# A change to a kernel

A Trainium2 kernel in raw Bass. Each change is traced through the code before it is run; then its result is given, and at the end why.

## The inputs

From the reference program:

~~~python
D_MODEL = 1024
BATCH = 1
SEQ = 256
DEPTH = 1
N_Q_HEADS = 16
N_KV_HEADS = 2
HEAD_DIM = 64
Q_PER_KV = N_Q_HEADS // N_KV_HEADS
WINDOW = 128
BLOCK = 128
ROPE_THETA = 500000.0
ROPE_DIM = HEAD_DIM // 4
ATTN_W = N_Q_HEADS * HEAD_DIM
KV_W = N_KV_HEADS * HEAD_DIM
CONV_CH = D_MODEL
CONV_WIDTH = 31
D_FF = 2816
PLE_DIM = 256
EPS = 1e-6
NEG_INF = -1e30
SPLIT_SIZES = (ATTN_W, KV_W, KV_W, 2 * CONV_CH, 2 * D_MODEL)
D_IN = sum(SPLIT_SIZES)
N_MOD = 9
GLA_HEADS = 4
GLA_DK = D_MODEL // 2
GLA_DV = D_MODEL
GLA_HK = GLA_DK // GLA_HEADS
GLA_HV = GLA_DV // GLA_HEADS
GLA_RANK = 16
GLA_TAU = 16.0
GLA_CHUNK = 64
FOX_HEADS = 16
FOX_HD = D_MODEL // FOX_HEADS
FOX_W = FOX_HEADS * FOX_HD
Q_BLOCK = 128
SPLITS = (GLA_DK, GLA_DK, GLA_DV, GLA_RANK, GLA_DV, FOX_W, FOX_W, FOX_W, FOX_HEADS, D_MODEL, D_MODEL)
IN_COLS = 2 * GLA_DK + 2 * GLA_DV + GLA_RANK + 3 * FOX_W + FOX_HEADS + 2 * D_MODEL
_drawn_inputs = setup_inputs
def setup_inputs(seed=0):
    out = dict(first_inputs(seed))
    for name, value in second_inputs(seed + 1).items():
        if name != "x":
            out[name + "_2"] = value
    return out
def setup_inputs(seed=0):
    import zlib
    import numpy as np
    out = dict(_drawn_inputs(seed))
    spreads = {}
    factors = {'mix_norm': 2.753,
     'q_norm': 8.0,
     'k_norm': 8.0,
     'sinks': 32.934,
     'dw_b': 4.133,
     'conv_ln_g': 3.019,
     'conv_ln_b': 8.0,
     'ffn2_norm': 3.12,
     'ple_gate_norm': 42.515,
     'g_post_2': 12.546,
     'b_a_2': 6.257,
     'b_f_2': 64.0,
     'g_gla_2': 29.6,
     'ple_norm': 6.191,
     'w_pb_2': 4.959}
    for name, (base, spread) in spreads.items():
        noise = np.random.default_rng([zlib.crc32(name.encode()), seed]).standard_normal(out[name].shape)
        drawn = base * np.exp(spread * noise) if base else spread * noise
        out[name] = __import__('jax').numpy.asarray(drawn.astype(out[name].dtype))
    for name, factor in factors.items():
        out[name] = (out[name] * factor).astype(out[name].dtype)
    return out
~~~

## The kernel

This version passes the check below. Parts that the changes do not touch are left out, as marked.

~~~python
from contextlib import ExitStack
import concourse.bass as bass
from concourse import mybir
F32 = mybir.dt.float32
F32R = mybir.dt.float32r
BF16 = mybir.dt.bfloat16
I32 = mybir.dt.int32
ALU = mybir.AluOpType
ACT = mybir.ActivationFunctionType
AX = mybir.AxisListType.X
P = 128
S = 256
T = S // P
D = 1024
KC = D // P
FF = 2816
FC = FF // P
HALF = 256
UPB = FF // HALF
UNIT = 1024
RING = 8
# ... lines 22 to 26 left out
HD = 64
GH = 4
# ... lines 29 to 96 left out
def two_blocks(nc, A, consts, out):
    ctx = ExitStack()
    with ctx:
        at = [nc.sbuf_base + 31 & ~31]
        def place(name, shape, dt=F32, base=None):
            size = 1
            for n in shape[1:]:
                size *= n
            size *= 2 if dt == BF16 else 4
            if base is None:
                base = at[0]
                at[0] += size + 31 & ~31
            return nc.alloc_sbuf_tensor_at(name, shape, dt, offset=base), base, base + (size + 31 & ~31)
        def keep(name, shape, dt=F32):
            return place(name, shape, dt)[0]
        raw, RAW0, e = place("raw", [P, RING, UNIT])
        w_lo, _, _ = place("w_lo", [P, RING, UNIT], F32R, RAW0)
        w_hi = keep("w_hi", [P, RING, UNIT], F32R)
        x = keep("x", [P, T, D])
        a_hi = keep("a_hi", [P, KC, S], F32R)
        a_lo = keep("a_lo", [P, KC, S], F32R)
        b_hi, B0, _ = place("b_hi", [P, KC, S], F32R)
        b_lo = keep("b_lo", [P, KC, S], F32R)
        m_hi, _, _ = place("m_hi", [P, D], F32R, B0)
        m_lo, _, _ = place("m_lo", [P, D], F32R, B0 + 8192)
        GT, GT0, _ = place("GT", [P, 3, D])
# ... lines 123 to 125 left out
        maskD = keep("maskD", [P, P], BF16)
        par = keep("par", [P, KC, NROW])
        csil = keep("csil", [P, KC])
        gain0 = keep("gain0", [P, KC])
        modA = keep("modA", [P, 3, KC])
        modB = keep("modB", [P, 3, KC])
        gq, GQ0, _ = place("gq", [P, HD])
        scaled_ident, _, _ = place("scaled_ident", [P, P], F32, GQ0)
        gk = keep("gk", [P, HD])
        sinkb = keep("sinkb", [P, NH])
# ... lines 136 to 145 stand in the diff
        nsink = keep("nsink", [P, NH])
        epsb = keep("epsb", [P, 3])
        half_ss = keep("half_ss", [P, 2])
        first_half = keep("first_half", [P, 4])
        root_bias = keep("root_bias", [P, 4])
        kd, KD0, _ = place("kd", [P, GH * S])
        shift, _, _ = place("shift", [P, KC, P], F32, KD0)
        junk, _, _ = place("junk", [P, D], F32, B0 + 12288)
        ys, _, _ = place("ys", [P, 2, 512], F32, KD0)
        ys_lo, _, _ = place("ys_lo", [P, 2, 512], F32R, KD0)
        at[0] += (RAW0 - at[0]) % 256
        ARENA2 = at[0]
        ada, ADA0, _ = place("ada", [P, 3, D])
        acc_m, ACC0, _ = place("acc_m", [P, 2, D])
        brow, BROW0, _ = place("brow", [1, D])
        ft, _, e = place("ft", [P, T, NFT], F32, GT0 + 4 * D)
        ft_lo, _, _ = place("ft_lo", [P, T, NFT], F32R, GT0 + 4 * D)
        ft_hi, _, e = place("ft_hi", [P, T, NFT], F32R, e)
        fw, _, e = place("fw", [96, NFT], F32, e)
        fws, _, e = place("fws", [96, NFT], F32R, e)
        assert e <= GT0 + 12 * D
        spec, _, _ = place("spec", [P, 2, 3, 512], F32, ADA0)
        fi, _, e = place("fi", [P, 3, S], F32, ACC0)
        fi_lo, _, _ = place("fi_lo", [P, 3, S], F32R, ACC0)
        fi_hi, _, e = place("fi_hi", [P, 3, S], F32R, e)
        ytmp, _, e = place("ytmp", [P, 512], F32, e)
        assert e <= BROW0
        ysq, _, _ = place("ysq", [P, 2, 512], F32, ACC0)
        y3, _, _ = place("y3", [M3 + 1, 2, 512], F32, BROW0)
        y3_lo, _, _ = place("y3_lo", [M3 + 1, 2, 512], F32R, BROW0)
        ARENA = at[0] + (RAW0 - at[0]) % 256
        hid_hi, _, e = place("hid_hi", [P, FC, S], F32R, ARENA)
        hid_raw, HR0, _ = place("hid_raw", [P, FC * S], F32, e)
        hid_lo, _, e = place("hid_lo", [P, FC, S], F32R, HR0)
        HB = e
        h, _, _ = place("h", [P, T, D], F32, HB)
        sg, _, e = place("sg", [P, 2, T, HALF], F32, HB)
        hid, _, e = place("hid", [P, 2, T, P], F32, e)
        turned_even, _, END = place("turned_even", [P, 4, 2, P], F32, e)
        turned_odd, _, _ = place("turned_odd", [P, 4, 2, P], F32, KD0)
        assert END <= nc.sbuf_usable_end, (END, nc.sbuf_usable_end)
        prow, _, e = place("prow", [NROW, D], F32, ARENA)
        grow8, _, _ = place("grow8", [KC, P], F32, e)
        csg, _, e = place("csg", [P, 2, T, HALF], F32, ARENA)
        cub, _, e = place("cub", [P, 2, T, HALF], F32, e)
# ... lines 191 to 197 left out
        wraw, _, v = place("wraw", [96, D], F32, U1)
        wst, _, v = place("wst", [96, D], F32R, v)
        assert v <= e
        qkv, Q0, e = place("qkv", [P, T, 1280], F32, e)
        gates, _, e = place("gates", [P, T, 2 * D], F32, e)
        lns, _, e = place("lns", [P, 16], F32, e)
        assert e <= END, (e, END)
        qT, _, _ = place("qT", [P, KC, S], F32, ARENA)
        cf, _, _ = place("cf", [P, KC, S], F32, ARENA)
        qsq, _, e = place("qsq", [P, T, 18, HD], F32, B0)
        rope, _, e = place("rope", [P, T, 4, 18, 8], F32, e)
        assert e <= GT0
        pr, _, e = place("pr", [P, 2, 512], F32, B0)
        pt, _, e = place("pt", [P, 2, 512], F32, e)
        kTz, _, e = place("kTz", [P, 2, 2, S], F32, e)
        kdup, _, e = place("kdup", [P, T, 2, 2, HD], F32, e)
        qs, _, e = place("qs", [P, T, NH], F32, e)
        nqs, _, e = place("nqs", [P, T, NH], F32, e)
        assert e <= GT0
        emb, _, e = place("emb", [P, T, D], F32, ARENA)
        grow, _, _ = place("grow", [P, D], F32, B0 + 4096)
        pin, _, _ = place("pin", [P, T, 256], F32, B0 + 12288)
        va, _, e = place("va", [P, T, D], F32, ARENA2)
        ra, _, e = place("ra", [P, T, D], F32, e)
        gates2, _, _ = place("gates2", [P, T, 2 * D], F32, ARENA2)
        qa, QA0, e = place("qa", [P, GH, S], F32, e)
        ka, _, e = place("ka", [P, GH, S], F32, e)
        ggla, _, e = place("ggla", [P, D], F32, e)
        bc, _, e = place("bc", [P, GH, S], F32, e)
        AT, _, e = place("AT", [P, 3, GH, P], F32, e)
        qb, _, e = place("qb", [AUG, NH, S], F32, e)
        kb, _, e = place("kb", [AUG, NH, S], F32, e)
        vb, _, e = place("vb", [P, T, D], F32, e)
        ga_ss, _, e = place("ga_ss", [P, 5, 8], F32, e)
        assert e <= nc.sbuf_usable_end
        glam, _, _ = place("glam", [P, NGLA, P], F32, GT0)
        zt, _, _ = place("zt", [P, T, 512], F32, B0)
        ya, _, e = place("ya", [P, GH, S], F32, B0 + 4096)
        la, _, e = place("la", [P, GH, S], F32, e)
        assert e <= GT0
        dd, _, e = place("dd", [P, 2, 512], F32, B0)
        gtmp, _, e = place("gtmp", [P, 512], F32, e)
        qk, _, e = place("qk", [P, GH * S], F32, e)
        lf, _, e = place("lf", [P, 3, T, NH], F32, B0 + 12288)
        Frow, _, e = place("Frow", [NH, 2, S], F32, e)
        smT, _, e = place("smT", [32, S], F32, e)
        assert e <= GT0
        pr2, _, e = place("pr2", [P, 2, 512], F32, QA0)
        pt2, _, e = place("pt2", [P, 2, 512], F32, e)
        oat, _, e = place("oat", [P, T, D], F32, e)
        ps = ctx.enter_context(nc.psum_tensor("ps", [P, 8, 512], F32))
        def acc(t, s):
            return ps[:, 2 * t + s, :]
# ... lines 251 to 261 left out
        def behind(t):
            return ps[:, 4 + 2 * t:6 + 2 * t, :].rearrange("p b n -> p (b n)")
# ... lines 264 to 267 left out
        def sem(name):
            if name not in sems:
                sems[name] = ctx.enter_context(nc.semaphore(name))
            return sems[name]
# ... lines 272 to 292 left out
        def ffn_units(wgu, wdn):
            up = [cols_units(wgu, j * HALF, 2 * HALF, FF + j * HALF) for j in range(UPB)]
            return up[0], row_units(wdn)
        ffn = [None] * 4
        ffn[0] = ffn_units(A["ffn1_wgu"][0], A["ffn1_wdown"][0])
# ... lines 298 to 310 left out
        ffn[1] = ffn_units(A["ffn2_wgu"][0], A["ffn2_wdown"][0])
        u_pp = row_units(A["ple_proj"][0])
        u_pg = row_units(A["ple_gate_w"][0])
        ffn[2] = ffn_units(A["w_gu1_2"][0], A["w_dn1_2"][0])
# ... lines 315 to 321 left out
        units.append(([v[:, :, 2048:2064], v[:, :, 6160:6176]], KC, 32))
# ... lines 323 to 325 left out
        u_pa = row_units(A["w_pa_2"][0])
        u_pb = row_units(A["w_pb_2"][0])
        u_wo2 = row_units(A["w_out_2"][0])
# ... lines 329 to 358 stand in the diff
            def __init__(self, part):
                self.part, self.at = part, 0
            def to(self, n):
                while self.at < min(n + LEAD, NU):
                    self.part(self.at)
                    self.at += 1
        NORM = {"f0": 0, "mix": 1, "f1": 2, "gate": 3, "f2": 4, "mix2": 5, "f3": 6}
        TURN = {"f0": 0, "mix": 1, "att": 2, "merge": 3, "f1": 4, "gate": 5, "f2": 6, "mix2": 7, "oa": 8, "att2": 9, "merge2": 10, "f3": 11}
        ONE_ROW = ["conv_ln_g", "conv_ln_b", "mix_norm", "ffn2_norm", "ple_gate_norm", "c_2"]
        MADE = {"merge": 0, "f2": 1, "mix2": 2, "oa": 3, "merge2": 4, "f3": 5}
# ... lines 369 to 376 left out
        FFN = ["f0", "f1", "f2", "f3"]
# ... lines 378 to 385 left out
        def pss_at(key, t, half=1):
            return {"f2": 2, "mix2": 6}[key] + 2 * t + half + 1 if key != "f3" else 10 + t + 1
        def ss_at(key, t, half=1):
# ... lines 389 to 393 left out
        def turn_to(key, t, c, n=1):
# ... lines 395 to 416 left out
        GROUPS = [(0, 4 * i, 4, 1) for i in range(4)] + [(1, 2 * i, 2, 2) for i in range(8)]
# ... lines 418 to 421 left out
        def score_bank(i):
            n, h0, nh, nk = GROUPS[i]
            return ps[:, 4, :].rearrange("p (h b k) -> p h b k", h=nh, b=nk)
        def mask_of(i, first):
            n, h0, nh, nk = GROUPS[i]
            blocks_ = const[:, C_W:C_D + P].rearrange("p (b k) -> p b k", k=P)
            blocks_ = blocks_[:, 2:3, :] if nk == 1 else blocks_[:, 0::2, :] if first else blocks_[:, 1:3, :]
            return blocks_.unsqueeze(1).to_broadcast([P, nh, nk, P])
# ... lines 430 to 435 left out
        def sink_masked_at(i):
            return sink_exps(i - 1) - 1
        @block.sync
# ... lines 439 to 449 stand in the diff
                    sp.dma_start(dst[:, :, 0:n // 2], src[0]).then_inc(landed[land_at[u]], 16)
                    sp.dma_start(dst[:, :, n // 2:n], src[1]).then_inc(landed[land_at[u]], 16)
            def gather_hidden(f, m, part, parts):
                n = min(2, UPB - 2 * m)
                if part == 0:
                    sp.wait_ge(sem("blocks_turned"), f * UPB + min(2 * m + 2, UPB))
                dst = gathered(m).rearrange("p (i b n) -> p i b n", i=4, b=n)
                for k in range(16 // parts * part, 16 // parts * (part + 1)):
                    i, q = k // 4, k % 4
                    sp.dma_start(dst[32 * q:32 * q + 32, i], turned(m)[32 * i:32 * i + 32, q, 0:n]).then_inc(sem(f"gathered{m % 2}"), 16)
# ... lines 460 to 471 left out
            for i in range(XQ):
                c = slice(i * XW, (i + 1) * XW)
                sp.dma_start(x[:, :, c], xs[:, :, c]).then_inc(sem(f"x_landed{i}"), 16)
# ... lines 475 to 482 left out
                    sp.wait_ge(sem("x_ready"), 25 + 2 * t + n)
# ... lines 484 to 486 left out
        def _(pool):
# ... lines 488 to 494 left out
            def tile_hi(key):
                g = MODS[key]
                for c, n in ((0, 1), (1, 1), (2, 2), (4, 2), (6, 2)):
                    pool.wait_ge(sem("shifted"), KC * T * g + c + n)
                    pool.tensor_copy(a_hi[:, c:c + n, 0:P], shift[:, c:c + n, :]).then_inc(sem("first_hi" if c == 0 else "act_hi"), 1)
# ... lines 500 to 541 left out
            for g in range(1, 3):
                pool.wait_ge(used, u_ap + 3 * g)
                pool.dma_start(GT[:, g, :], A["g_post_2"][0, g].partition_broadcast(P)).then_inc(sem("gpost_landed"), 16)
            for i in range(3):
                pool.wait_ge(used, u_cp + 2 * i)
                load_ada(ADA_F + i, ADA_F + i + 1)
            load_brow(1)
            pool.wait_ge(used, u_wo)
# ... lines 550 to 554 left out
            tile_hi("f2")
            load_ada(2 * ADA_F + 3, 3 * ADA_F)
            tile_hi("mix2")
            pool.wait_ge(sem("x_ready"), 20)
# ... lines 559 to 564 left out
            pool.dma_start(kb[HD:HD + 1, :, :], Frow[:, 1, :]).then_inc(sem("F_landed"), 16)
            tile_hi("f3")
        @block.scalar
        def _(act):
# ... lines 569 to 575 stand in the diff
                if tables[0] >= 1:
                    act.wait_ge(sem("table_used"), tables[0])
                tables[0] += 1
                act.activation(epsb[:, 1:2], epsb[:, 0:1], f).then_inc(sem("table_used"), 1)
            def square_root(key, dst, src, scale):
                act.activation(dst, src, ACT.Sqrt, scale=0.25 * scale, bias=epsb[:, 0:1]).then_inc(sem("sqrt_ready"), 1)
            def post_tile(key, t):
                act.activation(junk[:, :], wide(t), ACT.Square, accum_out=pss[:, t:t + 1]).then_inc(sem("pss_ready"), 1)
                act.wait_ge(sem("pss_ready"), pss_at(key, t))
                square_root(f"{key}_post{t}", rt[:, 1, t:t + 1], pss[:, t:t + 1], 1.0 / D)
            def post_squares(t, half):
                of = first_half[:, t:t + 1] if half == 0 else pss[:, t:t + 1]
                act.activation(junk[:, 512 * half:512 * half + 512], acc(t, half), ACT.Square, accum_out=of).then_inc(sem("pss_ready"), 1)
            def norm_squares(key, t):
                for half in range(2):
                    c = slice(512 * half, 512 * (half + 1))
                    of = first_half[:, 2 + t:3 + t] if half == 0 else ss[:, t:t + 1]
                    act.wait_ge(sem("x_ready"), 4 * (NORM[key] - 1) + 2 * t + half + 1)
                    act.activation(h[:, t, c], x[:, t, c], ACT.Square, accum_out=of).then_inc(sem("ss_ready"), 1)
            def biased_root(key, src, t, bias, count):
                act.wait_ge(sem("root_bias"), count)
                act.activation(rt[:, 1, t:t + 1], src[:, t:t + 1], ACT.Sqrt, scale=0.25 / D, bias=root_bias[:, bias:bias + 1])\
                   .then_inc(sem("sqrt_ready"), 1)
            def norm_tile(key, t):
                q = NORM[key]
                act.wait_ge(sem("x_ready"), 4 * q - 2 + 2 * t)
                act.activation(h[:, t, :], x[:, t, :], ACT.Square, accum_out=ss[:, t:t + 1]).then_inc(sem("ss_ready"), 1)
            def norm_root(key, t):
                act.wait_ge(sem("ss_ready"), ss_at(key, t))
# ... lines 605 to 609 left out
                    act.activation(h[:, t, :], x[:, t, :], ACT.Square, accum_out=ss[:, t:t + 1]).then_inc(sem("ss_ready"), 1)
            def tile_hi(key, t, c0=0, c1=KC):
                n = group(key)
                for c in range(c0, c1, n):
                    act.wait_ge(sem("turned"), 8 * TURN[key] + 4 * t + (c + n) // 2)
                    dst = a_hi[:, c:c + n, t * P:(t + 1) * P]
                    if key in MODS:
                        g = MODS[key]
                        if t == 1:
                            act.wait_ge(sem("act_lo"), 8 * TURN[key] + (c + n) // 2)
                        for k in range(c, c + n):
                            act.activation(shift[:, k, :], turn_to(key, t, k), ACT.Identity, scale=modA[:, g, k:k + 1], bias=modB[:, g, k:k + 1])                               .then_inc(sem("shifted"), 1)
                            if t == 1 and c == 0:
                                act.wait_ge(sem("shifted"), KC * (T * g + t) + k + 1)
                                act.activation(dst[:, k, :], shift[:, k, :], ACT.Copy).then_inc(sem("first_hi" if k == 0 else "act_hi"), 1)
                        if t == 0 or c == 0:
                            continue
                        act.wait_ge(sem("shifted"), KC * (T * g + t) + c + n)
                        i = act.activation(dst, shift[:, c:c + n, :], ACT.Copy)
                    elif key in SCALE_ROW:
                        for k in range(c, c + n):
                            i = act.activation(dst[:, k - c, :], turn_to(key, t, k), ACT.Copy, scale=gain(key, k))
                    else:
                        i = act.activation(dst, turn_to(key, t, c, n).rearrange("p (c n) -> p c n", c=n), ACT.Copy)
                    i.then_inc(sem("act_hi"), n // 2)
# ... lines 635 to 655 left out
                act.wait_ge(sem("first_tile"), done - 1)
                post_squares(0, 0)
                act.wait_ge(sem("first_tile"), done)
                post_squares(0, 1)
                act.wait_ge(sem("pss_ready"), pss_at(prev, 0))
# ... lines 661 to 663 left out
                act.wait_ge(sem("ss_ready"), ss_at(key, 0))
# ... lines 665 to 667 left out
                act.wait_ge(sem("first_tile"), done + 1)
# ... lines 669 to 671 left out
                act.wait_ge(sem("pss_ready"), pss_at(prev, 1))
# ... lines 673 to 681 left out
            def ffn_part(f):
                up, dn = ffn[f]
                for j in range(UPB):
# ... lines 685 to 695 left out
                    for t in range(T):
                        if j >= 2:
                            act.wait_ge(sem("hid_ready"), f * UPB + j - 1)
                        act.activation(sg[:, j % 2, t, :], acc(t, j % 2)[:, 0:HALF], ACT.Silu,
                                       scale=rstd[:, t:t + 1] if f < 2 else 1.0).then_inc(sem("silu_ready"), 1)
# ... lines 701 to 716 left out
            def weigh2(i):
                n, h0, nh, nk = GROUPS[i]
# ... lines 719 to 776 left out
            def weigh(i):
                n, h0, nh, nk = GROUPS[i]
# ... lines 779 to 787 left out
                for q in range(nh):
                    act.activation(pr[:, i % 2, q * L:(q + 1) * L], ps[:, 4, q * L:(q + 1) * L], ACT.Exp, bias=s[:, 1, q:q + 1],
                                   scale=qs[:, n, h0 + q:h0 + q + 1], accum_out=s[:, 2, q:q + 1]).then_inc(sem("a1_exp"), 1)
# ... lines 791 to 811 left out
            for slot in range(NMIX):
# ... lines 813 to 846 left out
                for t in range(T):
# ... lines 848 to 854 left out
                    elif kind == "qkv":
# ... lines 856 to 858 left out
                        act.activation(qsq[:, t, 8 * j:8 * j + n // HD, :].rearrange("p h d -> p (h d)"), acc(t, p % 2)[:, 0:n],
                                       ACT.Square, scale=r).then_inc(sem("mix_evac"), 1)
                    else:
                        if slot == NMIX - 1 and t == 1:
                            turned_hi("att", cs=range(2))
                        act.activation(gates[:, t, 512 * j:512 * j + 512], acc(t, p % 2), ACT.Copy, scale=r).then_inc(sem("mix_evac"), 1)
            turned_hi("att", cs=range(2, KC))
            for k in range(KC):
# ... lines 867 to 869 left out
                if 2 <= k < 6:
                    act.wait_ge(sem("yn_turned"), k - 1)
                    for c in range(2 * k - 4, 2 * k - 2):
                        g, b = ROW[("conv_ln_g", 0)], ROW[("conv_ln_b", 0)]
                        act.activation(cf[:, c, :], ps[:, LN_BANKS[k - 2], (c % 2) * S:(c % 2 + 1) * S], ACT.Silu,
                                       scale=par[:, c, g:g + 1], bias=par[:, c, b:b + 1]).then_inc(sem("cf_ready"), 1)
                    act.wait_ge(sem("cf_ready"), c + 1)
                    act.activation(b_hi[:, c - 1:c + 1, :], cf[:, c - 1:c + 1, :], ACT.Copy).then_inc(sem("b_hi_ready"), 1)
            act.activation(st[:, 0, 0, 0:T], rstd[:, :], ACT.Sigmoid)
            for half in range(2):
                for t in range(T):
                    v = gates[:, t, D * half:D * half + D]
                    act.activation(v, v, ACT.Sigmoid).then_inc(sem("gates_ready"), 1)
# ... lines 883 to 885 left out
            tile_hi("merge", 0)
            tile_hi("merge", 1)
            w.to(u_wo + KC + 2)
            folded_tiles("f1")
            ffn_part(1)
# ... lines 891 to 899 stand in the diff
            act.wait_ge(sem("first_tile"), FIRST_TILE["emb"])
            for n in range(2):
                c = slice(512 * n, 512 * (n + 1))
                act.activation(h[:, 0, c], ps[:, 4 + n, :], ACT.Sigmoid, scale=rstd[:, 0:1]).then_inc(sem("gate_ready"), 1)
            w.to(u_pg + KC + 1)
            for n in range(2):
                c = slice(512 * n, 512 * (n + 1))
                of = first_half[:, 2:3] if n == 0 else ss[:, 0:1]
# ... lines 908 to 920 stand in the diff
            def between(b):
                if b == 2:
                    act.wait_ge(sem("z_turned"), 1)
                    act.activation(qa[:, :, :].rearrange("p h n -> p (h n)"), ps[:, 4:6, :].rearrange("p b n -> p (b n)"), ACT.Copy)\
# ... lines 925 to 935 left out
            act.wait_ge(sem("first_tile"), FIRST_TILE["narrow"])
            act.activation(smT[:, 0:P], narrow_rows(0), ACT.Copy).then_inc(sem("mix2_evac"), 1)
            for b in BLOCKS2:
                u1 = after2(b)
                if b == 1:
                    act.wait_ge(used, u1)
                    for t in range(T):
                        act.activation(zt[:, t, :], acc(t, 1), ACT.Copy, scale=GDK ** -0.5).then_inc(sem("mix2_evac"), 1)
                    w.to(u1 + 2)
                    continue
                if b == 0:
                    act.wait_ge(used, u1)
                    act.activation(smT[:, P:S], narrow_rows(1), ACT.Copy).then_inc(sem("mix2_evac"), 1)
# ... lines 949 to 958 left out
                for t in range(T):
# ... lines 960 to 966 left out
                    elif b in (7, 8, 9, 10):
                        i = act.activation(heads_of(b, t, 0), src[0:HD, :].rearrange("p (h n) -> p h n", n=S), ACT.Copy,
                                           scale=HD ** -0.5 if b < 9 else 1.0)
# ... lines 970 to 1003 left out
            for half in range(2):
                for t in range(T):
                    v = gates2[:, t, D * half:D * half + D]
                    act.activation(v, v, ACT.Sigmoid).then_inc(sem("gates2_ready"), 1)
# ... lines 1008 to 1016 left out
            act.wait_ge(sem("first_tile"), FIRST_TILE["f3"])
            post_tile("f3", 0)
            act.wait_ge(sem("first_tile"), FIRST_TILE["f3"] + 1)
            act.activation(junk[:, 0:512], acc(1, 0), ACT.Square, accum_out=half_ss[:, 0:1]).then_inc(sem("ss_ready"), 1)
            act.wait_ge(used, ffn[3][1] + FC)
            act.activation(junk[:, 512:], acc(1, 1), ACT.Square, accum_out=pss[:, 1:2]).then_inc(sem("pss_ready"), 1)
            act.wait_ge(sem("pss_ready"), pss_at("f3", 1))
            act.wait_ge(sem("emb_ready"), T + 1)
            act.activation(rt[:, 1, 1:2], pss[:, 1:2], ACT.Sqrt, scale=0.25 / D, bias=half_ss[:, 1:2]).then_inc(sem("sqrt_ready"), 1)
        @block.vector
        def _(dve):
# ... lines 1028 to 1035 stand in the diff
                steps[0] += 1
                ins.then_inc(sem("dve_step"), 1)
                dve.wait_ge(sem("dve_step"), steps[0])
            def rsqrt(dst, src, scale, tmp, signal=None, count=0):
                v, a = tmp[0], tmp[1]
                then(dve.tensor_scalar(v, src, scale, EPS, ALU.mult, ALU.add))
                then(dve.tensor_scalar(dst.bitcast(I32), v.bitcast(I32), -0.5, 1597463007.0, ALU.mult, ALU.add))
                for n in range(3):
                    then(dve.tensor_tensor(a, dst, dst, ALU.mult))
                    then(dve.scalar_tensor_tensor(a, a, -0.5, v, ALU.mult, ALU.mult))
                    i = dve.scalar_tensor_tensor(dst, a, 1.5, dst, ALU.add, ALU.mult)
                    if n == 2 and signal is not None:
                        i.then_inc(signal, 1)
                        dve.wait_ge(signal, count)
                    else:
                        then(i)
# ... lines 1052 to 1068 left out
            def small(r, n=2):
                return [rt[:, 0, 0:n], rt[:, 1, 0:n]]
# ... lines 1071 to 1095 left out
            def tile_lo(key, t, c0=0, c1=KC):
                n = group(key)
                for c in range(c0, c1, n):
                    dve.wait_ge(sem("act_hi"), 8 * TURN[key] + 4 * t + (c + n) // 2)
                    dst = a_lo[:, c:c + n, t * P:(t + 1) * P]
                    hf = a_hi[:, c:c + n, t * P:(t + 1) * P].bitcast(F32)
                    if key in SCALE_ROW:
                        for k in range(c, c + n):
                            i = dve.scalar_tensor_tensor(dst[:, k - c, :], turn_to(key, t, k), gain(key, k), hf[:, k - c, :], ALU.mult, ALU.subtract)
                    elif key in MODS:
                        i = dve.tensor_tensor(dst, shift[:, c:c + n, :], hf, ALU.subtract)
                    else:
                        i = dve.tensor_tensor(dst, turn_to(key, t, c, n).rearrange("p (c n) -> p c n", c=n), hf, ALU.subtract)
                    i.then_inc(sem("act_lo"), n // 2)
# ... lines 1110 to 1128 left out
            def post_and_norm(prev, key, end):
# ... lines 1130 to 1167 left out
                dve.wait_ge(sem("ss_ready"), ss_at(key, 1, 0))
# ... lines 1169 to 1171 left out
                dve.wait_ge(sem("x_ready"), 4 * NORM[key])
# ... lines 1173 to 1177 left out
            def row_scales(key):
                q = NORM[key]
                dve.wait_ge(sem("ss_ready"), 2 * q + 2)
                rsqrt(rstd[:, :], ss[:, :], 1.0 / D, small(rt), sem("rstd_ready"), q + 1)
            def add_to_x(key, factor, t, end=None):
                if t == 0:
                    dve.wait_ge(sem("first_tile"), FIRST_TILE[key])
                else:
                    dve.wait_ge(used, end)
                for n in range(2):
                    c = slice(512 * n, 512 * (n + 1))
                    dve.scalar_tensor_tensor(x[:, t, c], acc(t, n), factor, x[:, t, c], ALU.mult, ALU.add).then_inc(sem("x_ready"), 1)
            def folded_tiles(prev, key, factor, end, ahead=0):
                add_to_x(prev, factor, 0)
                tile_lo(key, 0, 0, 4)
                add_to_x(prev, factor, 1, end)
# ... lines 1194 to 1200 stand in the diff
                    if units_between and c % 2 == 0 and c > 0:
                        w.to(c // 2 - 2 + c // 4)
                    dve.wait_ge(sem("act_hi"), 8 * k + c // 2 * 2 + 2)
                    src = ps[:, banks(key)[c // 2], (c % 2) * S:(c % 2 + 1) * S]
                    hf = hi[:, c, :].bitcast(F32)
                    if key == "f0":
                        i = dve.scalar_tensor_tensor(lo[:, c, :], src, gain(key, c), hf, ALU.mult, ALU.subtract)
                    else:
                        i = dve.tensor_tensor(lo[:, c, :], src, hf, ALU.subtract)
                    i.then_inc(sem("act_lo"), 1)
            def ffn_part(f):
                up, dn = ffn[f]
                for j in range(UPB):
# ... lines 1214 to 1229 left out
                    for t in range(T):
# ... lines 1231 to 1233 left out
                        dst, gate, up_rows = hid[:, :, t, :], *(b.rearrange("p (c n) -> p c n", n=P) for b in (sg[:, j % 2, t, :], acc(t, j % 2)[:, HALF:]))
# ... lines 1235 to 1322 left out
            def heaviest2(i):
                n, h0, nh, nk = GROUPS[i]
# ... lines 1325 to 1330 left out
            def take_values2(i):
                n, h0, nh, nk = GROUPS[i]
# ... lines 1333 to 1339 left out
            def heaviest(i):
                n, h0, nh, nk = GROUPS[i]
# ... lines 1342 to 1352 left out
            def take_values(i):
                n, h0, nh, nk = GROUPS[i]
# ... lines 1355 to 1529 left out
            for k in range(KC):
                w.to(u_ap + k + 4)
                if k >= 4:
                    c = 2 * k - 8
                    dve.wait_ge(sem("b_hi_ready"), k - 3)
                    for k in range(c, c + 2):
                        dve.tensor_tensor(b_lo[:, k, :], cf[:, k, :], b_hi[:, k, :].bitcast(F32), ALU.subtract).then_inc(sem("b_ready"), 1)
            w.to(u_cp + 4)
            dve.wait_ge(used, u_cp)
# ... lines 1539 to 1543 left out
            w.to(u_wo + KC + 2)
            folded_tiles("wo", "f1", 1.0, u_wo + KC)
            ffn_part(1)
            dve.wait_ge(sem("pin_hi"), 1)
# ... lines 1548 to 1591 stand in the diff
            ffn_part(2)
            post_and_norm("f2", "mix2", ffn[2][1] + FC)
            qf, kf, bf = (b_[:, :, :].rearrange("p h n -> p (h n)") for b_ in (qa, ka, bc))
            def by_head(v):
# ... lines 1596 to 1721 left out
            dve.wait_ge(used, u_pb)
# ... lines 1723 to 1729 left out
            dve.wait_ge(sem("pss_ready"), pss_at("f3", 0))
# ... lines 1731 to 1735 left out
            dve.wait_ge(sem("ss_ready"), ss_at("f3", 1) + 1)
            dve.tensor_scalar(half_ss[:, 1:2], half_ss[:, 0:1], 0.25 / D, 0.25 * EPS, ALU.mult, ALU.add).then_inc(sem("emb_ready"), 1)
            gated("f3", 1, 0)
            dve.wait_ge(sem("pss_ready"), pss_at("f3", 1))
            gated("f3", 1, 1)
            a, v, r = rt[:, 1, 1:2], rt[:, 0, 1:2], prs[:, 1:2]
            dve.wait_ge(sem("emb_ready"), T + 1)
            then(dve.scalar_tensor_tensor(v, pss[:, 1:2], 0.25 / D, half_ss[:, 1:2], ALU.mult, ALU.add))
            dve.wait_ge(sem("sqrt_ready"), ROOTS.index("f3_post1") + 1)
            then(dve.reciprocal(r, a))
            then(dve.scalar_tensor_tensor(a, v, r, a, ALU.mult, ALU.add))
            then(dve.reciprocal(r, a))
            post_sum("f3", 1, 0)
            post_sum("f3", 1, 1)
# ... lines 1750 to 1756 stand in the diff
                pe.wait_ge(lo_ready, u + 1)
                for kk in range(nk):
                    kc = k0 + kk
                    if chunks_of is not None:
                        act_ready(chunks_of, kc)
                    if kk == 1 and midway is not None:
# ... lines 1763 to 1768 left out
                i.then_inc(used, 1)
            def standing_unit(u, k0, banks_of):
                _, nk, n = units[u]
                pe.wait_ge(lo_ready, u + 1)
# ... lines 1773 to 1780 left out
                i.then_inc(used, 1)
            def narrow_unit(u, t):
                pe.wait_ge(lo_ready, u + 1)
# ... lines 1784 to 1794 left out
            def row_half(u, kc, t, last, hi, lo, bank):
                a = [v[:, kc, t * P:(t + 1) * P] for v in (hi, lo)]
                for x_, w_ in ((0, w_hi), (0, w_lo), (1, w_hi)):
                    for n in range(2):
                        i = pe.matmul(ps[:, bank + 2 * t + n, :], a[x_], slot(u, w_, 0, D, 512 * n, 512 * (n + 1)),
                                      start=kc == 0 and x_ == 0 and w_ is w_hi, stop=kc == last and x_ == 1)
                return i
# ... lines 1802 to 1822 left out
            def last_rows(u0, n, hi, lo, bank=0, late=None, halves=False):
                for k in range(n - SKEW, n):
                    pe.wait_ge(lo_ready, u0 + k + 1)
                    i = row_half(u0 + k, k, 0, n - 1, hi, lo, bank)
                i.then_inc(sem("first_tile"), 1)
                if halves:
                    for k in range(n - SKEW, n - 2):
                        row_half(u0 + k, k, 1, n - 1, hi, lo, bank).then_inc(used, 1)
                    for half in range(2):
                        for k in range(n - 2, n):
                            i = row_quarter(u0 + k, k, 1, half, n - 1, hi, lo)
                            if half == 1:
                                i.then_inc(used, 1)
                        if half == 0:
                            i.then_inc(sem("first_tile"), 1)
                    return
                for k in range(n - SKEW, n):
                    if k >= n - 2 and late is not None:
                        late(k - n + 2)
                    row_half(u0 + k, k, 1, n - 1, hi, lo, bank).then_inc(used, 1)
            def tile_ready(key, t, kc):
                n = group(key)
                if key in MODS and kc == 0:
                    pe.wait_ge(sem("first_lo"), T * MODS[key] + t + 1)
                else:
                    pe.wait_ge(sem("act_lo"), 8 * TURN[key] + 4 * t + (kc // n + 1) * n // 2)
            def first_rows(u0, key, src, n, hi, lo, bank=0, all_of=False):
                for t in range(T):
                    for k in range(SKEW):
                        if t == 0 and k == SKEW - 1 and src is not None:
                            turn_tile(key, src, 1)
                        pe.wait_ge(lo_ready, u0 + k + 1)
                        tile_ready(key, t, KC - 1 if all_of else k)
                        i = row_half(u0 + k, k, t, n - 1, hi, lo, bank)
                        if t == T - 1:
                            i.then_inc(used, 1)
            def first_cols(u0, dst, key, src, turn_at, n=4, behind_tile=None):
                for t in range(T):
                    for i in range(n):
                        if t == 0 and i == turn_at:
                            turn_tile(key, src, 1)
                        pe.wait_ge(lo_ready, u0 + i + 1)
                        for kk in range(2):
                            kc = 2 * (i % 4) + kk
                            if i < 4:
                                tile_ready(key, t, kc)
                            to = dst(t, i // 4)
                            a = [v[:, kc, t * P:(t + 1) * P] for v in (a_hi, a_lo)]
                            pe.matmul(to, a[0], slot(u0 + i, w_hi, kk, 512), start=kc == 0, stop=False)
                            pe.matmul(to, a[0], slot(u0 + i, w_lo, kk, 512), start=False, stop=False)
                            ins = pe.matmul(to, a[1], slot(u0 + i, w_hi, kk, 512), start=False, stop=kc == KC - 1)
                        if t == T - 1:
                            ins.then_inc(used, 1)
                    if t == 0 and turn_at == n:
                        turn_tile(key, src, 1)
                    if behind_tile is not None:
                        behind_tile(t)
            def turn_tile(key, src, t, c0=0, c1=KC):
                n = group(key)
                for c in range(c0, c1, n):
                    of = c // 4 + 1
                    if key in SCALE_ROW:
                        pe.wait_ge(sem("x_ready"), 4 * (NORM[key] - 1) + 2 * t + of)
                    else:
                        pe.wait_ge(sem("h_ready"), 4 * MADE[key] + 2 * t + of)
                    if t == 1 and n == 2:
                        pe.wait_ge(sem("act_lo"), 8 * TURN[key] + (c + n) // 2)
                    for k in range(c, c + n):
                        if key in MODS and t == 0:
                            i = pe.matmul(turn_to(key, t, k), x[:, t, k * P:(k + 1) * P], scaled_ident[:, :], start=True, stop=True)
                        else:
                            i = pe.transpose(turn_to(key, t, k), src[:, t, k * P:(k + 1) * P], ident)
                    i.then_inc(sem("turned"), n // 2)
            def busy(n, bank):
                for _ in range(n):
                    pe.matmul(ps[:, bank, :].rearrange("p (h k) -> p h k", k=P), identb[:, :], maskD[:, :].unsqueeze(1).to_broadcast([P, 4, P]),
                              start=True, stop=True, skip_group_check=True)
# ... lines 1900 to 1913 left out
            def ffn_part(f, late=None):
                up, dn = ffn[f]
                for j in range(UPB):
# ... lines 1917 to 1925 stand in the diff
                        if f == 0 and j == 0 and i == 3:
                            pe.wait_ge(sem("prow_landed"), 16 * (4 + len(ONE_ROW)))
                            for c in range(KC):
                                ins = pe.transpose(ps[:, 7, c * NROW:(c + 1) * NROW], prow[:, c * P:(c + 1) * P], ident[0:NROW, 0:NROW])
                            ins.then_inc(sem("params_turned"), 1)
                        if i == 3:
                            sum_mods(FFN[f], j)
# ... lines 1933 to 1984 left out
            def score_heads2(i):
                n, h0, nh, nk = GROUPS[i]
                L = nk * P
                bank = ps[:, 4, :]
# ... lines 1989 to 2007 left out
            def weighted_values2(i):
                n, h0, nh, nk = GROUPS[i]
# ... lines 2010 to 2017 left out
            def score_heads(i):
                n, h0, nh, nk = GROUPS[i]
                L = nk * P
                bank = ps[:, 4, :]
# ... lines 2022 to 2038 left out
            def weighted_values(i):
                n, h0, nh, nk = GROUPS[i]
# ... lines 2041 to 2168 left out
            for k in range(KC):
# ... lines 2170 to 2175 left out
                i.then_inc(used, 1)
# ... lines 2177 to 2193 left out
            def turn_gate(part):
                pe.wait_ge(sem("mod_taken"), 6)
                turn_tile("gate", x, 0, 4 * part, 4 * part + 4)
            ffn_part(1, late=turn_gate)
            for t in range(T):
                pe.wait_ge(sem("x_ready"), 4 * (NORM["gate"] - 1) + 2 * t + 2)
                for k in range(2):
                    pe.wait_ge(lo_ready, u_pp + k + 1)
                    i = row_half(u_pp + k, k, t, 1, b_hi, b_lo, 0)
                    if t == T - 1:
# ... lines 2204 to 2215 stand in the diff
            turn_tile("mix2", h, 0)
            def gla_scores(i):
                if i >= 1:
# ... lines 2219 to 2383 left out
~~~

## The check

Each version is built for the chip and then run in the instruction-level simulator with its race detector on. The run must end, and the outputs must be finite and agree with the reference within bounds. A version can fail by a data race, a semaphore race, a deadlock, NaN or inf, wrong values, a read of memory that it has not written, or a refusal by the build. The simulator fills memory that was never written with NaN and refuses most reads of bytes that still belong to an earlier tile.

## Change 1, to the kernel above

~~~diff
--- before.py
+++ after.py
@@ -136,10 +136,8 @@
         bfb = keep("bfb", [P, NH])
         baT = keep("baT", [P, GH])
         wa2 = keep("wa2", [16, 512])
-        ss = keep("ss", [P, 2])
-        rstd = keep("rstd", [P, 2])
-        pss = keep("pss", [P, 2])
-        prs = keep("prs", [P, 2])
+        sums, SUMS0, _ = place("sums", [P, 4, 8])
+        ss, rstd, pss, prs = (place(name, [P, 2], F32, SUMS0 + 32 * k)[0] for k, name in enumerate(("ss", "rstd", "pss", "prs")))
         rt = keep("rt", [P, 3, 36])
         rs36 = keep("rs36", [P, 36])
         st = keep("st", [P, 4, 6, 4])
@@ -329,30 +327,42 @@
         ffn[3] = ffn_units(A["w_gu2_2"][0], A["w_dn2_2"][0])
         NU = len(units)
         EXTRA = 6
-        held = range(u_wo2, u_wo2 + EXTRA)
-        home, freed_by, last_user = [], [], [None] * RING
+        own = {u_pg + 2: 0, u_pg + 3: 1}
+        own.update({u_wo2 + k: 2 + k for k in range(EXTRA)})
+        home, freed_by, last_user, turn_of = [], [], [None] * RING, 0
         for u in range(NU):
-            if u in held:
-                home.append(RING + u - u_wo2)
+            if u in own:
+                home.append(None)
                 freed_by.append(None)
             else:
-                r = (u - (EXTRA if u >= u_wo2 else 0)) % RING
+                r = turn_of % RING
+                turn_of += 1
                 home.append(r)
                 freed_by.append(last_user[r])
                 last_user[r] = u
-        raw2, _, e = place("raw2", [P, EXTRA, UNIT], F32, QA0)
-        w_lo2, _, _ = place("w_lo2", [P, EXTRA, UNIT], F32R, QA0)
-        w_hi2, _, e = place("w_hi2", [P, EXTRA, UNIT], F32R, e)
+        raw_own, lo_own, hi_own = [], [], []
+        at_own = [ARENA + 8 * S * 4, HR0 + 8 * S * 4] + [QA0 + 8 * D * k for k in range(EXTRA)]
+        for k, base in enumerate(at_own):
+            raw_own.append(place(f"raw_own{k}", [P, UNIT], F32, base)[0])
+            v, _, e = place(f"lo_own{k}", [P, UNIT], F32R, base)
+            lo_own.append(v)
+            v, _, e = place(f"hi_own{k}", [P, UNIT], F32R, e)
+            hi_own.append(v)
         assert e <= HB
         def room(u, ring, extra):
-            return extra[:, u - u_wo2] if u in held else ring[:, home[u]]
+            return extra[own[u]] if u in own else ring[:, home[u]]
         count = [0] * (RING + EXTRA // 2)
         need, land_at = [], []
         for u in range(NU):
-            which = RING + (u - u_wo2) // 2 if u in held else home[u]
+            if u in own:
+                which = RING + (own[u] if own[u] < 2 else (own[u] - 2) // 2)
+            else:
+                which = home[u]
             count[which] += 16 * len(units[u][0])
-            need.append(32 if u in held else count[which])
+            need.append(count[which])
             land_at.append(which)
+        for k in range(0, EXTRA, 2):
+            need[u_wo2 + k] = need[u_wo2 + k + 1]
         landed = [sem(f"raw_landed{r}") for r in range(RING + EXTRA // 2)]
         hi_ready, lo_ready, used = sem("w_hi_ready"), sem("w_lo_ready"), sem("unit_used")
         class Stream:
@@ -439,11 +449,13 @@
         def _(sp):
             def load_unit(u):
                 src, nk, n = units[u]
+                if u == u_pg + 2:
+                    sp.wait_ge(used, ffn[1][1] + 18)
                 if u == u_wo2:
                     sp.wait_ge(used, u_pa + 3)
                 if freed_by[u] is not None:
                     sp.wait_ge(used, freed_by[u] + 1)
-                dst = room(u, raw, raw2)[:, 0:nk * n].rearrange("p (c n) -> p c n", c=nk)
+                dst = room(u, raw, raw_own)[:, 0:nk * n].rearrange("p (c n) -> p c n", c=nk)
                 if len(src) == 1:
                     sp.dma_start(dst, src[0]).then_inc(landed[land_at[u]], 16)
                 else:
@@ -569,7 +581,7 @@
             def hi_part(u):
                 _, nk, n = units[u]
                 act.wait_ge(landed[land_at[u]], need[u])
-                act.activation(room(u, w_hi, w_hi2)[:, 0:nk * n], room(u, raw, raw2)[:, 0:nk * n], ACT.Copy).then_inc(hi_ready, 1)
+                act.activation(room(u, w_hi, hi_own)[:, 0:nk * n], room(u, raw, raw_own)[:, 0:nk * n], ACT.Copy).then_inc(hi_ready, 1)
             w = Stream(hi_part)
             tables = [0]
             def load_table(f):
@@ -891,9 +903,9 @@
             act.wait_ge(sem("pin_turned"), 1)
             act.activation(b_hi[:, 0:2, :].rearrange("p c n -> p (c n)"), ps[:, 4, :], ACT.Copy).then_inc(sem("pin_hi"), 1)
             folded_tiles("gate", ahead=u_pg + 2)
-            w.to(u_pg + 6)
             for t in range(T):
                 act.activation(emb[:, t, :], wide(t), ACT.Square, accum_out=pss[:, t:t + 1]).then_inc(sem("pss_ready"), 1)
+            w.to(u_pg + 6)
             act.wait_ge(sem("rstd_ready"), NORM["gate"] + 1)
             act.activation(st[:, 0, 0, 0:T], rstd[:, :], ACT.Sigmoid)
             w.to(u_pg + KC)
@@ -908,13 +920,17 @@
                 act.wait_ge(sem("x_ready"), 13 + n)
                 act.activation(h[:, 0, c], x[:, 0, c], ACT.Square, accum_out=of).then_inc(sem("ss_ready"), 1)
             w.to(u_pg + KC + 2)
+            tile_hi("f2", 0)
             act.wait_ge(used, u_pg + KC)
-            act.activation(h[:, 1, :], behind(1), ACT.Sigmoid, scale=rstd[:, 1:2]).then_inc(sem("gate_ready"), 1)
-            tile_hi("f2", 0)
+            for n in range(2):
+                c = slice(512 * n, 512 * (n + 1))
+                act.activation(h[:, 1, c], acc(1, n), ACT.Sigmoid, scale=rstd[:, 1:2]).then_inc(sem("gate_ready"), 1)
             load_table(ACT.Sqrt)
+            w.to(u_pg + KC + 3)
             norm_tile("f2", 1)
             norm_root("f2", 1)
             load_table(ACT.Silu)
+            w.to(u_pg + KC + 4)
             tile_hi("f2", 1)
             ffn_part(2)
             post_and_norm("f2", "mix2", ffn[2][1] + FC)
@@ -1028,8 +1044,8 @@
             def lo_part(u):
                 _, nk, n = units[u]
                 dve.wait_ge(hi_ready, u + 1)
-                dve.tensor_tensor(room(u, w_lo, w_lo2)[:, 0:nk * n], room(u, raw, raw2)[:, 0:nk * n],
-                                  room(u, w_hi, w_hi2)[:, 0:nk * n].bitcast(F32), ALU.subtract).then_inc(lo_ready, 1)
+                dve.tensor_tensor(room(u, w_lo, lo_own)[:, 0:nk * n], room(u, raw, raw_own)[:, 0:nk * n],
+                                  room(u, w_hi, hi_own)[:, 0:nk * n].bitcast(F32), ALU.subtract).then_inc(lo_ready, 1)
             w = Stream(lo_part)
             steps = [0]
             def then(ins):
@@ -1194,7 +1210,8 @@
                 tile_lo(key, 0, 4)
                 w.to(ahead)
                 tile_lo(key, 1)
-                row_scales(key)
+                if key != "gate":
+                    row_scales(key)
             def turned_lo(key, hi=a_hi, lo=a_lo, units_between=False, cs=range(KC)):
                 k = TURN[key]
                 for c in cs:
@@ -1548,44 +1565,40 @@
             dve.tensor_tensor(b_lo[:, 0:2, :].rearrange("p c n -> p (c n)"), ps[:, 4, :],
                               b_hi[:, 0:2, :].rearrange("p c n -> p (c n)").bitcast(F32), ALU.subtract).then_inc(sem("pin_lo"), 1)
             folded_tiles("f1", "gate", 0.5, ffn[1][1] + FC, ahead=u_pg + 2)
+            dve.wait_ge(sem("ss_ready"), 2 * NORM["gate"] + 2)
+            dve.wait_ge(sem("pss_ready"), 2)
+            rsqrt(sums[:, 1:4:2, 0:2], sums[:, 0:4:2, 0:2], 1.0 / D, [rt[:, k, 0:4].rearrange("p (a b) -> p a b", b=2) for k in range(2)],
+                  sem("rstd_ready"), NORM["gate"] + 1)
             w.to(u_pg + 6)
-            dve.wait_ge(sem("pss_ready"), 2)
             dve.wait_ge(sem("grow_landed"), 16)
-            rsqrt(prs[:, :], pss[:, :], 1.0 / D, small(rt))
-            for t in range(T):
+            for t in (1, 0):
                 dve.scalar_tensor_tensor(emb[:, t, :], wide(t), prs[:, t:t + 1], grow[:, :], ALU.mult, ALU.mult).then_inc(sem("emb_ready"), 1)
-            w.to(u_pg + KC)
             dve.wait_ge(sem("emb_ready"), T)
-            def gate_emb(t):
-                dve.wait_ge(sem("gate_ready"), t + 2)
-                then(dve.tensor_tensor(h[:, t, :], h[:, t, :], emb[:, t, :], ALU.mult))
-            def emb_sum(t, n):
-                c = slice(512 * n, 512 * (n + 1))
-                dve.tensor_tensor(x[:, t, c], x[:, t, c], h[:, t, c], ALU.add).then_inc(sem("x_ready"), 1)
-            for n in range(2):
-                c = slice(512 * n, 512 * (n + 1))
-                dve.wait_ge(sem("gate_ready"), n + 1)
-                then(dve.tensor_tensor(h[:, 0, c], h[:, 0, c], emb[:, 0, c], ALU.mult))
-                dve.tensor_tensor(x[:, 0, c], x[:, 0, c], h[:, 0, c], ALU.add).then_inc(sem("x_ready"), 1)
+            def gate_sum(t):
+                for n in range(2):
+                    c = slice(512 * n, 512 * (n + 1))
+                    dve.wait_ge(sem("gate_ready"), 2 * t + n + 1)
+                    then(dve.tensor_tensor(h[:, t, c], h[:, t, c], emb[:, t, c], ALU.mult))
+                    dve.tensor_tensor(x[:, t, c], x[:, t, c], h[:, t, c], ALU.add).then_inc(sem("x_ready"), 1)
+            gate_sum(0)
+            w.to(u_pg + KC - 1)
             dve.wait_ge(sem("ss_ready"), ss_at("f2", 0, 0))
             then(dve.tensor_scalar(root_bias[:, 2:3], first_half[:, 2:3], 1.0 / D, EPS, ALU.mult, ALU.add))
-            w.to(u_pg + KC + 1)
             dve.wait_ge(sem("ss_ready"), ss_at("f2", 0))
             then(dve.scalar_tensor_tensor(rt[:, 0, 0:1], ss[:, 0:1], 1.0 / D, root_bias[:, 2:3], ALU.mult, ALU.add))
             factor = row_root(rstd[:, 0:1], rt[:, 0, 0:1], rt[:, 1, 0:1])
             dve.wait_ge(sem("x_ready"), 14)
             scaled_turn("f2", factor)
-            gate_emb(1)
+            w.to(u_pg + KC + 2)
             chunk_lo("f2", 0, 0)
             chunk_lo("f2", 0, 1)
-            emb_sum(1, 0)
-            tile_lo("f2", 0, 2, 4)
-            emb_sum(1, 1)
-            w.to(u_pg + KC + 2)
-            tile_lo("f2", 0, 4)
+            tile_lo("f2", 0, 2)
+            gate_sum(1)
+            w.to(u_pg + KC + 3)
             tile_root("f2", 1)
             dve.wait_ge(sem("x_ready"), 16)
             normalise("f2", 1)
+            w.to(u_pg + KC + 4)
             chunk_lo("f2", 1, 0)
             chunk_lo("f2", 1, 1)
             tile_lo("f2", 1, 2)
@@ -1750,7 +1763,7 @@
         @block.tensor
         def _(pe):
             def slot(u, buf, kk, n, c0=0, c1=None):
-                a = room(u, buf, w_hi2 if buf is w_hi else w_lo2)[:, kk * n:(kk + 1) * n]
+                a = room(u, buf, hi_own if buf is w_hi else lo_own)[:, kk * n:(kk + 1) * n]
                 return a[:, c0:c1 if c1 is not None else n]
             def col_unit(u, k0, dst, hi=a_hi, lo=a_lo, midway=None, chunks_of=None):
                 _, nk, n = units[u]
@@ -1917,9 +1930,9 @@
                     if j >= 2:
                         pe.wait_ge(sem("hid_ready"), f * UPB + j - 1)
                     if j == 0 and f > 0:
-                        first_cols(up, acc, FFN[f], x if f == 1 else h, (0, 2, 3, 5)[f], 6 if f == 3 else 4)
+                        first_cols(up, acc, FFN[f], x if f == 1 else h, 2 if f == 1 else 5, 4 if f == 1 else 6)
                         continue
-                    for i in range(2 if f == 3 and j == 1 else 0, 4):
+                    for i in range(2 if f >= 2 and j == 1 else 0, 4):
                         if f == 0 and j == 0 and i in (1, 2):
                             turn("f0", x, (i + 1,))
                         col_unit(up + 4 * j + i, 2 * i, lambda t: acc(t, j % 2), chunks_of=FFN[f] if j == 0 else None)
@@ -2204,12 +2217,19 @@
                         i.then_inc(used, 1)
                 if t == 0:
                     turn_tile("gate", x, 1)
-            first_rows(u_pg, "gate", None, KC, a_hi, a_lo, bank=4, all_of=True)
-            last_rows(u_pg, KC, a_hi, a_lo, bank=4)
-            pe.wait_ge(sem("emb_ready"), T)
-            busy(6, 0)
-            pe.wait_ge(sem("gate_ready"), T + 1)
-            turn_tile("f2", h, 0)
+            tile_ready("gate", 0, KC - 1)
+            for k in range(KC):
+                pe.wait_ge(lo_ready, u_pg + k + 1)
+                i = row_half(u_pg + k, k, 0, KC - 1, a_hi, a_lo, 4)
+            i.then_inc(sem("first_tile"), 1)
+            pe.wait_ge(sem("emb_ready"), 1)
+            for k in range(KC):
+                tile_ready("gate", 1, k)
+                if k == KC - 2:
+                    pe.wait_ge(sem("emb_ready"), T)
+                    pe.wait_ge(sem("gate_ready"), T)
+                    turn_tile("f2", h, 0)
+                row_half(u_pg + k, k, 1, KC - 1, a_hi, a_lo, 0).then_inc(used, 1)
             ffn_part(2)
             pe.wait_ge(sem("mod_taken"), 9)
             busy(4, 7)
~~~

### Trace

1. Hunks in order.
- ss, rstd, pss and prs become separate tensors placed over `sums` [P,4,8].
- Ring homes use `turn_of`. Units u_pg+2 and u_pg+3 get private slots at ARENA+8192 and HR0+8192, and the u_wo2 units go to QA0+8192k. `need` and `land_at` change.
- SP gains `wait_ge(used, ffn[1][1] + 18)`.
- `hi_part`, `lo_part` and `slot` use the new lists.
- Scalar: the two emb squares of `wide(t)` move before `w.to(u_pg + 6)`. The gate sigmoid of tile 1 is split, reads `acc(1, n)` and comes after `tile_hi("f2", 0)`. More `w.to` calls are added.
- Vector: `row_scales` is skipped for gate, one joint rsqrt replaces two, the emb order becomes (1, 0), and `gate_sum` is new.
- PE: `first_cols` takes 6 units for f2. The u_pg loop runs tile 0 on banks 4,5 and tile 1 on banks 2,3, and `turn_tile("f2", h, 0)` sits at k = 6.

2. Sums. The four sit at SUMS0+0, 32, 64 and 96, and a row of `sums` is 8×4 = 32 bytes. Rows 0,2 are ss,pss and rows 1,3 are rstd,prs. `sums[:, 1:4:2, 0:2]` is [P,2,2], and the temporaries `rt[:, k, 0:4]` rearranged are [P,2,2] too. The total is 128 bytes, as the four padded keeps were. The reads of ss and pss follow `ss_ready` ≥ 8 and `pss_ready` ≥ 2. rstd_ready still gets its one gate increment, now from the rsqrt with count 4. Layout and count agree.

3. Private slots. A hid chunk is 1024 bytes, so ARENA+8192 for 8192 bytes is hid_hi chunks 8..15, and HR0+8192 is the same chunks of hid_lo. SP waits for down unit 17 to be used, which on the in-order PE is past chunks 8..15. `emb` is ARENA..ARENA+8192 and ends where the first slot starts. ffn 2 hidden data comes only after PE has consumed u_pg+3. No overlap in time.

4. Slots at QA0. Six times 8192 is 49152 bytes, the old raw2 plus w_hi2 span. DMA now also writes upper offsets, over qb and kb. The old DMA already overwrote pr2, pt2 and all of oat under the same `used` ≥ u_pa+3, which a sound base allows only after the attention, and therefore its score matmuls, has finished. The new offsets are covered too.

5. Semaphore sharing. landed[8] carries u_pg+2 (16), then u_wo2 and u_wo2+1 (32, 48). The fix-up loop makes both of the latter wait for 48. landed[9] is alike, and landed[10] reaches 32. The u_wo2 loads start after `used` ≥ u_pa+3, which follows the scalar wait for 16. No increment can be mistaken.

6. Deadlock in the gate stretch. LEAD is left out; 2 fits the f1 counts (`w.to(u_wo + KC + 2)` gives up+3, the fourth unit). PE's tile 0 pass needs lo up to u_pg+7 while used stays u_pg. That unit's ring predecessor is now ten back, u_pg−3, so the load needs only u_pg−2. The vector `w.to(u_pg + 6)` reaches u_pg+7. Scalar `w.to(u_pg + KC + 1)` reaches u_pg+10, needing used ≥ u_pg+1, which PE gives at k = 0 of tile 1 after `emb_ready` ≥ 1. At k = 6 PE needs h_ready from `scaled_turn`, which needs gate_ready 2 and the scalar squares, both possible by then. Unit up+5 = u_pg+13 needs used ≥ u_pg+6, also met. No cycle appears.

7. Banks of the new tile 1. `row_half(..., 1, ..., 0)` writes banks 2,3, earlier `wide(1)`. The first emb product is t = 1, so `emb_ready` ≥ 1 frees them from the vector read, and the vector waited for pss_ready 2, so the scalar square is also behind. Tile 0 of f2 goes through `turn_to`, which is left out. Banks 4,5 are released by gate_ready 2, banks 0,1 by emb_ready 2, and banks 6,7 are no longer used by the gate product. a_hi columns 0:P were last read by PE before the turn.

8. What orders the moved squares? The line is `act.activation(emb[:, t, :], wide(t), ACT.Square, accum_out=pss[:, t:t + 1])`, reading banks 0,1 and then 2,3. The writer is PE's u_pp loop: t = 0 matmuls, then `turn_tile("gate", x, 1)`, then the t = 1 matmuls with `then_inc(used, 1)`. There is no `wait_ge(used, ...)` between `folded_tiles("gate", ahead=u_pg + 2)` and the squares.

9. The old closure: `w.to(u_pg + 6)` ran `hi_part(u_pg + 7)`, which waits for landed. SP had issued that load after used ≥ (u_pg+7−8)+1 = u_pg, which is u_pp+2, both u_pp units finished. The ordering came through the ring.

10. The new code: before the squares the stream is only at ahead = u_pg+2, hence unit u_pg+3, whose load needs used ≥ ffn[1][1]+18 = u_pg−6. Even u_pg+7 would now need just u_pg−2. Could `tile_hi("gate", 1)` order it? It waits for `turned` counts of gate tile 1. Those transposes precede the t = 1 u_pp matmuls in PE order, so they prove wide(0) complete and say nothing about wide(1). x_ready 12 is signalled by the vector before those matmuls. No printed wait puts the square of banks 2,3 after their write.

11. Consequence: scalar may read banks 2,3 while PE writes them. The Trainium skill's PSUM page says that two engines on one bank and quadrant at once raise a collision and that colliding reads return wrong data. Parts of the scalar `folded_tiles` are left out. It is a generic helper also used for f1, and only a hidden wait on u_pp's completion there would cover this.

12. Remaining: the split tile 1 sigmoid waits `used` ≥ u_pg+8 and reads acc(1,n), banks 2,3. rstd[:,1] is rewritten only after gate_ready 4. `first_cols` with 6 units matches `range(2 ...)` at j = 1 for f ≥ 2.

13. Weighing: the layout, counts and liveness hold. The square of `wide(1)` lost the ring ordering it depended on, through both the move and the two private slots. The forecast is a data race on PSUM banks 2,3 between scalar and PE, with the left-out helper lines as the remaining doubt.

Verdict before the run: it fails with a data race (chance of passing: 24 in 100).

### Result

The version failed with a data race.

~~~text
PsumBankConflict: PSUM bank conflict (core 0): Activation READ(ps) and the earlier PE WRITE(ps) both use PSUM bank 2, partitions 0-31, and nothing orders them: the earlier instruction is PE instruction #2803 and engine Activation is only synchronized with PE instructions through #2792.
Prior Instruction I-10043 :  PE Matmult out=[dt.float32@ps_set+1024:[[4096, 128], [1, 512]]] in=[dt.float32r@w_hi_51_set+1024:[[8192, 128], [1, 512]], dt.float32r@b_lo_56_set+384:[[2048, 128], [1, 128]]] start_tensor_calc=False stop_tensor_calc=True tile_size=(128, 128) tile_position=(0, 0) 
Current Instruction I-2861 : ACT Activation out=[dt.float32@emb_143_set+1024:[[2048, 128], [1, 1024]], dt.float32@pss_79_set+1:[[2, 128], [1, 1]]] in=[dt.float32@ps_set+1024:[[4096, 128], [1, 1024]], 0, 1, 0] func=ActivationFunctionType.Square  update:S[pss_ready]++1
~~~

## Why change 1 failed

Another version passed the same check. Against the failing version:

~~~diff
--- before.py
+++ after.py
@@ -136,8 +136,8 @@
         bfb = keep("bfb", [P, NH])
         baT = keep("baT", [P, GH])
         wa2 = keep("wa2", [16, 512])
-        sums, SUMS0, _ = place("sums", [P, 4, 8])
-        ss, rstd, pss, prs = (place(name, [P, 2], F32, SUMS0 + 32 * k)[0] for k, name in enumerate(("ss", "rstd", "pss", "prs")))
+        sums = keep("sums", [P, 4, 8])
+        ss, rstd, pss, prs = (sums[:, k, 0:2] for k in range(4))
         rt = keep("rt", [P, 3, 36])
         rs36 = keep("rs36", [P, 36])
         st = keep("st", [P, 4, 6, 4])
@@ -903,6 +903,7 @@
             act.wait_ge(sem("pin_turned"), 1)
             act.activation(b_hi[:, 0:2, :].rearrange("p c n -> p (c n)"), ps[:, 4, :], ACT.Copy).then_inc(sem("pin_hi"), 1)
             folded_tiles("gate", ahead=u_pg + 2)
+            act.wait_ge(used, u_pp + 2)
             for t in range(T):
                 act.activation(emb[:, t, :], wide(t), ACT.Square, accum_out=pss[:, t:t + 1]).then_inc(sem("pss_ready"), 1)
             w.to(u_pg + 6)
~~~

The message pairs a scalar read of PSUM with a PE write to bank 2. The read is `act.activation(emb[:, t, :], wide(t), ACT.Square, ...)` at t = 1. Its input starts at element 1024, which is bank 2, and it writes `emb` from 1024 and `pss` element 1. The write uses `b_lo` at +384 = chunk 1 (256) + tile 1 (128). That is the last `row_half` of the u_pp loop, and it comes after `turn_tile("gate", x, 1)`.

In the passing kernel `w.to(u_pg + 6)` stood before the squares. With LEAD 2, which is not printed, it reached unit u_pg+7. Its ring predecessor was u_pg−1, so its load waited for `used` ≥ u_pg = u_pp+2, and both u_pp units were done.

The change moved the squares ahead of that call. Only `ahead=u_pg + 2` precedes them, reaching u_pg+3, whose load needs `used` ≥ ffn[1][1]+18 = u_pg−6. With two units taken off the ring, u_pg+7 itself would need only u_pg−2.

`act.wait_ge(used, u_pp + 2)` restores the order directly and is a cure for the reported conflict. The passing version also differs in a second place: `ss`, `rstd`, `pss` and `prs` become slices of the one tensor `sums`, at the same offsets, instead of separate tensors placed over it. That hunk adds no wait and moves no PSUM access, so it cannot order the square. Whether the joint rsqrt would have passed without it is not run. The rule is in the message and in the PSUM page: engines sharing a bank and quadrant need an order. By that page an overlap on a chip raises PSUM_COLLISION and can return wrong data. How often it would overlap is not run.

The trace in hindsight. The forecast was right. Steps 8 to 10 decided it: no printed wait orders `wide(1)`, and the gate transposes prove only what precedes them. The message settles the doubt of step 11 about the left-out lines of `folded_tiles`: the scalar engine is synchronized only through #2792, eleven before #2803. That fits the gate transposes as the last known PE work, likely, since the write is the eleventh of tile 1's twelve matmuls. Step 6 rested on a guessed LEAD of 2. Step 7 left `turn_to` open. The run stopped at the square, so the joint rsqrt of step 2, which waits for `pss_ready` ≥ 2, is not run in this version, and the gate stretch of steps 6, 7 and 12 is not tested to its end. Step 2 checked only addresses and counts, and did not ask whether the simulator accepts a read through `sums` of bytes written through `ss` and `pss`; the repair changed exactly those lines.

To carry over. When a PSUM read moves ahead of a weight-stream call, or units leave the ring, recompute which `used` value the stream had waited for before that read, and find an explicit wait that covers the last matmul into those banks.
